# A change to a kernel

A Trainium2 kernel in raw Bass. Each change is traced through the code before it is run; then its result is given, and at the end why.

## The inputs

From the reference program:

~~~python
D_MODEL = 1024
BATCH = 1
SEQ = 128
DEPTH = 2
DEC_BATCH = 1
DEC_SEQ = 512
PAST_LEN = 128
GRID_W = 64
N_HEADS = 8
HEAD_DIM = 64
W_ATT = N_HEADS * HEAD_DIM
NA_ROWS = 8
NA_COLS = 16
NA_SPAN = 2 * NA_COLS
ROPE_BASE = 10000.0
Q_BLOCK = 128
W_CONV = 512
CONV_K = 31
W_POOL = 512
POOL_WINDOWS = (2, 4, 8, 16)
POOL_GROUP = W_POOL // len(POOL_WINDOWS)
W_SGU = 512
SGU_GROUPS = 4
SGU_GROUP_W = W_SGU // SGU_GROUPS
SGU_CHUNK = 128
N_BRANCH = 4
BRANCH_W = 512
N_EXPERTS = 16
EC_CAPACITY = 2
D_EXPERT = 1024
EPS = 1e-6
NEG_INF = -1e30
IN_SIZES = (W_ATT, W_ATT, W_ATT, 2 * W_CONV, W_POOL, W_SGU, W_SGU, N_BRANCH * D_MODEL)
D_IN = sum(IN_SIZES)
IN_SPLITS = tuple(int(s) for s in np.cumsum(IN_SIZES)[:-1])
kernel_name = "hybrid_diffusion_parallel_mixer_step"
_drawn_inputs = setup_inputs
def setup_inputs(seed: int = 0) -> dict:
    key = jax.random.key(seed)
    ks = iter(jax.random.split(key, 40))
    nrm = lambda shape, s: jax.random.normal(next(ks), shape, jnp.float32) * s
    D = D_MODEL
    return {
        'x_prompt': nrm((BATCH, SEQ, D), 1.0),
        'x_sample': nrm((DEC_BATCH, DEC_SEQ, D), 1.0),
        'cache_k': nrm((DEC_BATCH, DEPTH, N_HEADS, PAST_LEN, HEAD_DIM), 1.0),
        'cache_v': nrm((DEC_BATCH, DEPTH, N_HEADS, PAST_LEN, HEAD_DIM), 1.0),
        'c': nrm((DEC_BATCH, D), 1.0),
        'c_ctx': nrm((D,), 1.0),
        'w_ada': nrm((DEPTH, D, 6 * D), 0.5 * D ** -0.5),
        'b_ada': nrm((DEPTH, 6 * D), 0.02),
        'norm1_g': 1.0 + nrm((DEPTH, D), 0.02),
        'w_in': nrm((DEPTH, D, D_IN), D ** -0.5),
        'rpb': nrm((DEPTH, N_HEADS, 2 * NA_ROWS - 1, 2 * NA_COLS - 1), 0.1),
        'conv_w': nrm((DEPTH, CONV_K, W_CONV), CONV_K ** -0.5),
        'conv_b': nrm((DEPTH, W_CONV), 0.02),
        'conv_ln_g': 1.0 + nrm((DEPTH, W_CONV), 0.02),
        'conv_ln_b': nrm((DEPTH, W_CONV), 0.02),
        'pool_w': nrm((DEPTH, len(POOL_WINDOWS), POOL_GROUP, POOL_GROUP), POOL_GROUP ** -0.5),
        'pool_scale': 1.0 + nrm((DEPTH, W_POOL), 0.02),
        'sgu_ln_g': 1.0 + nrm((DEPTH, W_SGU), 0.02),
        'sgu_ln_b': nrm((DEPTH, W_SGU), 0.02),
        'sgu_w': nrm((DEPTH, SGU_GROUPS, SGU_CHUNK, SGU_CHUNK), SGU_CHUNK ** -0.5),
        'sgu_b': 1.0 + nrm((DEPTH, SGU_GROUPS, SGU_CHUNK), 0.02),
        'w_branch': nrm((DEPTH, N_BRANCH, BRANCH_W, D), BRANCH_W ** -0.5),
        'w_out': nrm((DEPTH, D, D), D ** -0.5),
        'norm2_g': 1.0 + nrm((DEPTH, D), 0.02),
        'w_router': nrm((DEPTH, D, N_EXPERTS), D ** -0.5),
        'w1': nrm((DEPTH, N_EXPERTS, D, D_EXPERT), D ** -0.5),
        'w3': nrm((DEPTH, N_EXPERTS, D, D_EXPERT), D ** -0.5),
        'w2': nrm((DEPTH, N_EXPERTS, D_EXPERT, D), D_EXPERT ** -0.5),
        'final_g': 1.0 + nrm((D,), 0.02),
    }
def setup_inputs(seed=0):
    import zlib
    import numpy as np
    out = dict(_drawn_inputs(seed))
    spreads = {}
    factors = {'cache_k': 3.915,
     'cache_v': 3.288,
     'norm1_g': 2.902,
     'rpb': 8.0,
     'conv_b': 7.116,
     'conv_ln_g': 8.0,
     'conv_ln_b': 21.395,
     'pool_scale': 8.0,
     'sgu_ln_g': 8.0,
     'sgu_ln_b': 8.0,
     'sgu_b': 8.0,
     'norm2_g': 6.863,
     'final_g': 7.448}
    for name, (base, spread) in spreads.items():
        noise = np.random.default_rng([zlib.crc32(name.encode()), seed]).standard_normal(out[name].shape)
        drawn = base * np.exp(spread * noise) if base else spread * noise
        out[name] = __import__('jax').numpy.asarray(drawn.astype(out[name].dtype))
    for name, factor in factors.items():
        out[name] = (out[name] * factor).astype(out[name].dtype)
    return out
~~~

## The kernel

This version passes the check below. Parts that the changes do not touch are left out, as marked.

~~~python
from contextlib import ExitStack
import numpy as np
import concourse.bass as bass
from concourse import mybir
F32 = mybir.dt.float32
U32 = mybir.dt.uint32
I32 = mybir.dt.int32
ALU = mybir.AluOpType
ACT = mybir.ActivationFunctionType
AX = mybir.AxisListType.X
P = 128
LAYERS = 2
D = 1024
# ... lines 14 to 17 left out
TT = TOK // P
# ... lines 19 to 30 left out
NE = 16
CAPL, CAPC = 2 * LAT // NE, 2 * CTX // NE
CAP = CAPL + CAPC
# ... lines 34 to 42 left out
ACT_CHUNKS = 2
WIDE = 48
# ... lines 45 to 56 stand in the diff
PROJ = 2 * len(PAIRED)
MIX_ORDER = []
GATE_PAIRS = KC // 2 * 4
HK = KC // 2
for _l in range(LAYERS):
    _order = [("ada", _n) for _n in range(ADA_EARLY[0])] if _l == 0 else []
    for _name in PHASES:
        _n = ada_phase(_l, _name)
        _order += [(_name, 0)] if (_l, _name) != (0, "conv0") else []
        _order += [("ada", _n)] if _n is not None else []
# ... lines 67 to 73 stand in the diff
PAIR_SLOTS = [(2, 0), (2, 0)]
SUM_SLOT = 1
ADA_SLOTS = (0, 1, 2, 0)
# ... lines 77 to 84 stand in the diff
        BLOCK_AT[l][block] = len(SLOT_OF)
    FILL_OF.append(SLOT_OF.count(slot))
    SLOT_OF.append(slot)
for _l in range(LAYERS):
    MIX_AT.append(len(SLOT_OF))
    for _n, _b in enumerate(MIX_ORDER[_l]):
        if _b[0] in PHASE_SLOT:
            _slot = PHASE_SLOT[_b[0]]
        elif _b[0] == "ada":
            _slot = ada_slot(_l, _b[1])
        else:
            _slot = SUM_SLOT if _b[0] == "sums" or _b == ("out", 0) else PAIR_SLOTS[_l][0 if _b[0] == "out" else _b[1] % 2]
        take(_slot, _l, _b)
    for _n, _b in enumerate(NEXT_ADA if _l == 0 else []):
        take(ADA_SLOTS[_n], 1, _b)
# ... lines 100 to 105 stand in the diff
    return k // 2 + 1 if (l, norm) == (0, 0) else 4 + 2 * l + norm
SQUARES = [("in", 0), ("conv", 0), ("mix", 0), ("in", 1), ("conv", 1), ("mix", 1), ("in", 2)]
# ... lines 108 to 130 left out
    at, out = 0, {}
# ... lines 132 to 145 left out
def step_kernel(nc, a):
    with ExitStack() as ctx:
# ... lines 148 to 165 left out
        small = sb("small", 112)
        PS = [ctx.enter_context(nc.psum_tensor(f"ps{i}", [P, 2, 512], F32)) for i in range(4)]
# ... lines 168 to 173 left out
        ones, ident, perm = con("ones", P), con("ident", P), con("perm", P)
        cosT, sinT = con("cos", LAT), con("sin", LAT)
        mod3 = mod[:, :].rearrange("p (c g) -> p c g", g=2)
# ... lines 177 to 185 left out
        vT = br_att
        first_block = region_x[:, 1024:5120]
# ... lines 188 to 193 stand in the diff
        psum_a = region_r[:, 4 * PLEN:5 * PLEN]
        psum_b = region_r[:, 5 * PLEN:6 * PLEN]
# ... lines 196 to 199 left out
        val = region_r[:, 2048:4608].rearrange("p (t c) -> p t c", t=TT)
# ... lines 201 to 265 left out
        index = region_r[0:NE, 1536:1536 + CAP].bitcast(I32)
# ... lines 267 to 286 left out
        S = {n: sem(n) for n in names}
# ... lines 288 to 294 left out
            def link(ins, name=own):
                eng.wait_ge(S[name], inc(ins, name))
# ... lines 297 to 302 left out
        def _(sp):
            def load(n, src):
                s = SLOT_OF[n]
                sp.wait_ge(slot_used[s], FILL_OF[n] + 1)
                sp.dma_start(slots[s][:, 0:src.shape[1]], src).then_inc(slot_loaded[s], 16)
# ... lines 308 to 310 left out
            for slot in range(len(slots)):
                sp.sem_inc(slot_used[slot], 1)
            for l in range(LAYERS):
# ... lines 314 to 319 left out
                def load_expert(n):
                    load(EXP_AT[l] + n, expert_block(n))
                whole = 0
                for n, (name, p) in enumerate(MIX_ORDER[l]):
                    if name == "sums":
                        continue
                    load(MIX_AT[l] + n, a["w_pair"][l, p] if name == "pair" else a[f"w_mix{l}"][whole])
# ... lines 327 to 334 left out
                if l == 0:
                    for n, b in enumerate(NEXT_ADA[:SLOTS]):
                        load(BLOCK_AT[1][b], a["w_ada"][n])
                for n in range(2, EXP_BLOCKS * NE):
                    if SLOT_OF[EXP_AT[l] + n] == SLOTS + 2:
                        need("ctx_out_done", 2)
                    load_expert(n)
# ... lines 342 to 347 stand in the diff
            sp.wait_ge(stored, 16 * KC)
            sp.wait_ge(kv_stored, 2 * 16 * LAYERS)
        @block.tensor
        def _(pe):
            pending = []
            def mm(*args, **kw):
# ... lines 354 to 365 left out
            def over_partitions(ps, total, ranges, done):
                for b, t0, t1 in ranges:
                    last = (pe.matmul if b else mm)(ps[:, b, 0:t1 - t0], ones, total[:, t0:t1], start=True, stop=True)
                last.then_inc(done, 1)
            def norm_sum(key):
                if key[0] == "mix":
                    pe.wait_ge(S["square_used"], ADD_AT[key] + KC - 1)
                    mm(PS[2][:, 0, :], ones, rstd[:, 0:LAT], start=True, stop=True).then_inc(S["norm_sum"], 1)
# ... lines 374 to 379 left out
                for step, (name, n, k) in enumerate((("sq_dve", 1, 5), ("sq_act", 3, 2), ("sq_pool", 1, 1), ("sq_sum", 1, 7))):
                    need(name, n)
                    for b, t0, t1 in columns("half"):
                        last = (pe.matmul if step else mm)(PS[1][:, b, 0:t1 - t0], ones, x_sq[:, k, t0:t1], start=step == 0, stop=step == 3)
# ... lines 384 to 388 left out
            def layer(l):
                need = needs(pe, l)
                block_at = BLOCK_AT[l]
# ... lines 392 to 395 left out
                def tile_slot():
                    n = tile[0]
                    tile[0] += 1
# ... lines 399 to 405 stand in the diff
                def project(w, m, split):
                    ps = tile_slot()
                    for k in range(KC):
                        if tile[0] == 1:
                            h_chunk("in", l, k)
                        for b, t0, t1 in columns(split):
                            args = dict(start=k == 0, stop=k == KC - 1)
# ... lines 413 to 422 stand in the diff
                            ps[32 * g:32 * (g + 1), 0, :], cond[:, 2 * k:2 * k + 32], w[:, k, :], start=k < 4,
                            stop=k >= 4, tile_position=(0, 32 * g))
                    last.then_inc(S["ada_rows"], 1)
                    read(BLOCK_AT[l]["ada", n])
                def ada_turn(l, n, ps, row):
                    pe.wait_ge(S["ada_row_in"], ADA_BLOCKS * l + n + 1)
# ... lines 429 to 439 stand in the diff
                    def quarter(n, m):
                        for k in (2 * n, 2 * n + 1):
                            if m == 0:
                                h_chunk("in", 0, k)
                            for b, t0, t1 in columns("group"):
                                last = mm(tiles[m][:, b, 0:t1 - t0], first_w[:, k, m * P:(m + 1) * P], h[:, k, t0:t1],
# ... lines 446 to 448 left out
                    def first_turn(n):
                        if n:
                            pe.wait_ge(S["ada_part_in"], n)
                        ada_turn(0, n, PS[3], ada_row)
                    pe.wait_ge(start_in, 16)
                    norm_sum(("in", 0))
                    ada_rows(0, 0, PS[3])
                    first_turn(0)
                    pe.wait_ge(first_in, 16)
                    for n in range(4):
                        quarter(n, 0)
                        if n < 3:
                            ada_rows(0, n + 1, PS[3])
                        quarter(n, 1)
# ... lines 463 to 468 stand in the diff
                        project(w, m, "group")
                    if m == 2:
                        ada_ps = tile_slot()
                        ada_beside_rows("conv0", ada_ps)
                ada_beside_turn("conv0", ada_ps)
                if l:
                    read(block_at["conv0", 0])
                w = weights(block_at["conv1", 0])
                for m in range(4):
                    project(w, m, "group")
                    if m == 1:
                        ada_ps = tile_slot()
                        ada_beside_rows("conv1", ada_ps)
                    if m == 2:
                        ada_beside_turn("conv1", ada_ps)
                read(block_at["conv1", 0])
                sums = block_at["sums", 0]
                left, right = slice(0, HALF), slice(HALF, TOK)
                def gate_step(bank, w, src, start):
                    for k in range(HK):
                        ins = (pe.matmul if k == HK - 1 else mm)(
# ... lines 490 to 492 left out
                def proj_pair(q, in_mid=None, in_late=None):
# ... lines 494 to 502 left out
                    else:
                        pe.wait_ge(S["ada_part_in"], ADA_BLOCKS * l + ADA_EARLY[l] + 2)
# ... lines 505 to 539 left out
                for q, phase in ((0, "pool"), (2, "u")):
                    proj_pair(q)
                    if phase == "pool":
                        need("conv_sig", 2 * BC)
                    ada_beside_rows(phase, PS[2])
                    proj_pair(q + 1, lambda: ada_beside_turn(phase, PS[2]))
                    read(block_at[phase, 0])
                w = weights(block_at["v", 0])
                for t in range(TT):
# ... lines 549 to 555 stand in the diff
                    last.then_inc(S["tile_done"], 1)
                    if t == 1:
                        ada_beside_rows("v", PS[3])
# ... lines 559 to 565 stand in the diff
                    conv_sum("conv_mean")
                def conv_variance():
# ... lines 568 to 585 left out
                def turn_values():
                    need("v_in", 2 * PAIRS)
                    for t in range(TT):
# ... lines 589 to 592 left out
                        for m in range(PAIRS):
                            last = pe.transpose(PS[3][:, t % 2, m * P:(m + 1) * P], vT[:, m, t * P:(t + 1) * P], ident)
# ... lines 595 to 635 left out
                def scores(u):
# ... lines 637 to 639 left out
                    else:
                        need("cache_in", 32)
                        need("sgu_ready", BC)
                        pe.wait_ge(S["ada_part_in"], ADA_BLOCKS * (l + 1))
# ... lines 644 to 828 left out
                def next_ada(*steps):
                    for step, n in steps:
# ... lines 831 to 834 left out
                        else:
                            pe.wait_ge(S["ada_part_in"], ADA_BLOCKS * (l + 1) + n)
# ... lines 837 to 851 left out
                def context_sum():
                    need("ctx_squared", 2)
                    for k in range(KC):
                        last = (mm if k < KC - 1 else pe.matmul)(
                            PS[2][:, 1, 0:CTX], ones, ctx_sq[:, k, :], start=k == 0, stop=k == KC - 1)
                    last.then_inc(S["ctx_norm_sum"], 1)
                def turn_tokens(first, rows, n, done):
                    for t in (range(LAT // P) if first else (LAT // P,)):
                        last = pe.transpose(PS[2][0:n, t // 4, (t % 4) * P:(t % 4 + 1) * P], rows(t), ident)
# ... lines 861 to 881 left out
                y_ps = PS[1][:, 0, 0:HC]
# ... lines 883 to 889 stand in the diff
                def expert_block(n, turns, ps, moving, done):
                    w = weights(EXP_AT[l] + n, turns)
                    for m in range(4):
                        for k in range(KC):
                            for at in range(0, P, WCOLS):
                                z = (m, k, at) == (3, KC - 1, P - WCOLS)
                                ins = (pe.matmul if z else mm)(
# ... lines 897 to 922 left out
                for b in range(LAST_BLOCKS):
# ... lines 924 to 930 stand in the diff
                layer(l)
        @block.scalar
        def _(sc):
# ... lines 934 to 946 left out
            def modulate(l, norm, chunks=range(KC)):
                at = KC * NORM_AT["mix" if norm else "in", l]
                for k in chunks:
                    sc.wait_ge(S["mod_ready"], mods(l, norm, k))
                    sc.wait_ge(S["xr_ready"], at + k + 1)
                    if k < ACT_CHUNKS:
                        sc.activation(h[:, k, LAT:TOK], h[:, k, LAT:TOK], ACT.Identity, scale=msc[:, norm, k, 1:2],
                                      bias=mod3[:, 24 * norm + k, 1:2])
                    sc.activation(h[:, k, 0:LAT], h[:, k, 0:LAT], ACT.Identity, scale=msc[:, norm, k, 0:1],
                                  bias=mod3[:, 24 * norm + k, 0:1]).then_inc(S["h_ready"], 1)
            def ada_rows_in(l, n, ps, row):
                sc.wait_ge(S["ada_rows"], ADA_BLOCKS * l + n + 1)
                sc.activation(row[:, n % 2, :], ps[:, 0, :], ACT.Copy).then_inc(S["ada_row_in"], 1)
            def ada_parts_in(l, n, ps):
                sc.wait_ge(S["ada_turned"], ADA_BLOCKS * l + n + 1)
                if l or n:
                    sc.wait_ge(S["mod_sum"], ADA_BLOCKS * l + n)
                sc.activation(ada_part, ps[:, 1, :].rearrange("p (m g c) -> p m g c", m=4, g=4)[:, :, :, 0:2],
                              ACT.Copy).then_inc(S["ada_part_in"], 1)
            def layer(l):
                need = needs(sc, l)
                def tile_of(phase, m):
# ... lines 969 to 977 stand in the diff
                        .then_inc(S["gate_copy"], 1)
# ... lines 979 to 997 left out
                if l == 0:
# ... lines 999 to 1002 left out
                    ada_rows_in(0, 0, PS[3], ada_row)
                    ada_parts_in(0, 0, PS[3])
                    for n in range(4):
                        modulate(0, 0, (2 * n, 2 * n + 1))
                        if n < 3:
                            ada_rows_in(0, n + 1, PS[3], ada_row)
                            ada_parts_in(0, n + 1, PS[3])
# ... lines 1010 to 1029 left out
                for q in (0, 1):
                    proj_in(q, (lambda: ada_parts_beside("pool", PS[2])) if q % 2 else None)
                    for m in range(2):
                        g, out = 2 * q + m, proj_tile(q, m)
                        sc.activation(zp[:, g, PPAD:PPAD + LAT], out[:, 0:LAT], ACT.Copy).then_inc(S["pool_in"], 1)
                        sc.activation(zp[:, g, PCTX:PCTX + CTX], out[:, LAT:TOK], ACT.Copy).then_inc(S["pool_in"], 1)
# ... lines 1036 to 1074 left out
                def by_group(q, m, dst, ctx_dst, scale, name):
                    out = proj_tile(q, m)
                    sc.activation(group_major(dst), in_rows(out[:, 0:LAT]), ACT.Copy, scale=scale).then_inc(S[name], 1)
                    sc.activation(ctx_dst, out[:, LAT:TOK], ACT.Copy, scale=scale).then_inc(S[name], 1)
# ... lines 1079 to 1130 left out
                def copy_turned(u, hb):
# ... lines 1132 to 1135 left out
                    if hb == 0:
                        sc.activation(sig[:, TOK:TOK + n * P], PS[2][:, 1, 0:n * P], ACT.Copy).then_inc(S["pt_ready"], 1)
# ... lines 1138 to 1141 left out
                    sc.activation(sq[:, 896:896 + n * P], PS[2][:, 1, 0:n * P], ACT.Copy).then_inc(S["pt_ready"], 1)
# ... lines 1143 to 1167 left out
                for p in range(GATE_PAIRS):
# ... lines 1169 to 1202 left out
                    if p == 0:
                        need("v_tok", TT)
                        sc.dma_start(a["new_v"][l], val[:, 4, :]).then_inc(kv_stored, 16)
# ... lines 1206 to 1213 left out
                def logit_rows_in(part):
                    need("logits", part)
                    b, t0, t1 = ((0, 0, LAT), (1, LAT, TOK))[part - 1]
                    sc.activation(logit_flat[:, t0:t1], PS[3][:, b, 0:t1 - t0], ACT.Copy).then_inc(S["logit_rows"], 1)
# ... lines 1218 to 1230 left out
                for k in range(KC):
                    sc.wait_ge(S["mod_ready"], mods(l, 1, k))
                    sc.wait_ge(S["xr_ready"], KC * NORM_AT["mix", l] + k + 1)
                    sc.activation(h[:, k, 0:LAT], h[:, k, 0:LAT], ACT.Identity, scale=msc[:, 1, k, 0:1],
                                  bias=mod3[:, 24 + k, 0:1]).then_inc(S["h_ready"], 1)
# ... lines 1236 to 1242 left out
                for k in range(4):
                    sc.activation(h[:, k, LAT:TOK], h[:, k, LAT:TOK], ACT.Identity, scale=msc[:, 1, k, 1:2],
                                  bias=mod3[:, 24 + k, 1:2]).then_inc(S["hc_act"], 1)
                next_ada(("rows", 0))
                logit_rows_in(2)
                if l + 1 < LAYERS:
# ... lines 1249 to 1253 left out
                take_slots(nc, sc, mybir.EngineType.Activation, index, 0, h, xs, CAPL, CAPL + 5).then_inc(S["xs_first"], 1)
# ... lines 1255 to 1259 left out
                def next_slots(e, c0, c1):
                    if e < NE:
                        return take_slots(nc, sc, mybir.EngineType.Activation, index, e, h, xs_next, c0, c1)
# ... lines 1263 to 1266 left out
                for e in range(1, NE):
                    if e < NE - 1:
                        need("xs_ready", e)
                        next_slots(e + 1, 0, CAP // 2)
                    silu(2 * e)
# ... lines 1272 to 1281 stand in the diff
        def _(v):
            link, inc = linker(v, "dve_step")
# ... lines 1284 to 1299 left out
            def first_modulation(n):
                v.wait_ge(S["mod_sum"], n + 1)
                for at in (2 * n, KC + 2 * n):
                    link(v.tensor_tensor(mod3[:, at:at + 2, :], mod3[:, at:at + 2, :],
                                         par("b_ada", 48)[:, at:at + 2].unsqueeze(2).broadcast_to([P, 2, 2]), ALU.add))
                link(v.scalar_tensor_tensor(msc[:, 0, 2 * n:2 * n + 2, :], mod3[:, KC + 2 * n:KC + 2 * n + 2, :], 1.0,
# ... lines 1306 to 1312 stand in the diff
                link(v.scalar_tensor_tensor(msc[:, norm], mod3[:, 24 * norm + 8:24 * norm + 16, :], 1.0,
                                            par(g, KC).unsqueeze(2).broadcast_to([P, KC, 2]), ALU.add, ALU.mult),
                     "mod_ready")
# ... lines 1316 to 1321 stand in the diff
                    normalised(0, 2)
# ... lines 1323 to 1342 left out
                def conv_input(c):
# ... lines 1344 to 1346 left out
                    ps, yp = PS[TILES.index(tile) % 3], ypad[:, c, :]
# ... lines 1348 to 1433 left out
                for t in range(TT):
                    need("v_turned", t + 1)
                    v.tensor_copy(val[:, t, :], PS[3][:, t % 2, :]).then_inc(S["v_tok"], 1)
# ... lines 1437 to 1631 left out
                take_slots(nc, v, mybir.EngineType.DVE, index, 0, h, xs, CAPL + 5, CAPL + 11).then_inc(S["xs_first"], 1)
                v.tensor_tensor(gates_laid, best.unsqueeze(1).broadcast_to([NE, NE, CAP]),
                                ident[0:NE, 0:NE].unsqueeze(2).broadcast_to([NE, NE, CAP]), ALU.mult).then_inc(S["gates_laid"], 1)
# ... lines 1635 to 1653 left out
                v.sem_inc(S["y_copied"], 1)
                for i in range(HALVES):
# ... lines 1656 to 1668 left out
                    if i == HALVES - 2 and l + 1 < LAYERS:
# ... lines 1670 to 1673 left out
                add_slots(nc, v, mybir.EngineType.DVE, index, NE - 2, x, y_gated, HELPED, CAP).then_inc(S["y_helped"], 1)
                copy_y(HALVES - 2)
                copy_y(HALVES - 1)
                need("y_scaled", HALVES)
                need("y_added", NE - 1)
# ... lines 1679 to 1684 stand in the diff
                link(v.tensor_tensor(x_sq[:, 7, :], x_sq[:, 7, :], x_sq[:, 6, :], ALU.add))
                need("sq_act", 4)
# ... lines 1687 to 1689 left out
                if l + 1 < LAYERS:
                    normalise(("in", l + 1), 4 * l + 5)
            for l in range(LAYERS):
                layer(l)
            inverse_root(("in", LAYERS), 4 * LAYERS + 1)
# ... lines 1695 to 1698 left out
        def _(g):
            link, inc = linker(g, "pool_step")
            def ada_sum(l, n, raw):
                g.wait_ge(S["ada_part_in"], ADA_BLOCKS * l + n + 1)
                link(g.tensor_tensor(ada_part[:, :, 0:2, :], ada_part[:, :, 0:2, :], ada_part[:, :, 2:4, :], ALU.add),
                     "ada_half")
                if n < 4:
                    at, by_pair = raw[:, 0:2 * KC, :].rearrange("p (s c) g -> p s c g", s=2)[:, :, 2 * n:2 * n + 2, :], \
                        ada_part.rearrange("p (s c) h g -> p s c h g", s=2)
                    g.tensor_tensor(at, by_pair[:, :, :, 0, :], by_pair[:, :, :, 1, :], ALU.add).then_inc(S["mod_sum"], 1)
                    return
                g.tensor_tensor(raw[:, 4 * n:4 * n + 4, :], ada_part[:, :, 0, :], ada_part[:, :, 1, :],
                                ALU.add).then_inc(S["mod_sum"], 1)
            def modulate_context(l, norm, chunks=range(KC)):
                at = KC * NORM_AT["mix" if norm else "in", l]
                for k in chunks:
                    if k < ACT_CHUNKS:
                        continue
                    g.wait_ge(S["mod_ready"], mods(l, norm, k))
                    g.wait_ge(S["xr_ready"], at + k + 1)
                    g.tensor_scalar(h[:, k, LAT:TOK], h[:, k, LAT:TOK], msc[:, norm, k, 1:2],
                                    mod3[:, 24 * norm + k, 1:2], ALU.mult, ALU.add).then_inc(S["hc_ready"], 1)
            def layer(l):
# ... lines 1722 to 1730 stand in the diff
                    modulate_context(l, 0)
                at_sums = BLOCK_AT[l]["sums", 0]
# ... lines 1733 to 1741 left out
                g.sem_inc(slot_loaded[SUM_SLOT], 16)
                def weight_sums(q):
                    if q < PROJ:
                        at, w, (sum1, sum2, sum4) = proj_block(l, q), proj_weights(l, q), proj_sums
                    else:
                        at, w, (sum1, sum2, sum4) = BLOCK_AT[l]["pair", q - PROJ], pair_weights(l, q - PROJ)[0], w_sums[l]
# ... lines 1748 to 1765 left out
                def pool_chunk(c):
# ... lines 1767 to 1778 left out
                    for e, (at, apart) in enumerate(((0, PCTX - PPAD), (LAT - 8, PCTX - PPAD - LAT + CTX))):
# ... lines 1780 to 1782 left out
                    n = PLEN - 2 * PPAD
# ... lines 1784 to 1816 stand in the diff
                    low, high = branch_in[n][:, 0:BK, :], branch_in[n][:, BK:BC, :]
                    def free(step):
# ... lines 1819 to 1849 left out
                for p in range(1, GATE_PAIRS):
# ... lines 1851 to 1853 left out
                    if p in (3, 6, 8):
                        head = 2 * (3, 6, 8).index(p) + 2
                        build_bias(head)
                        build_bias(head + 1)
                for k in range(4, KC):
                    g.wait_ge(S["mod_ready"], mods(l, 1, k))
                    need("xc_norm", 1)
                    g.tensor_scalar(h[:, k, LAT:TOK], h[:, k, LAT:TOK], msc[:, 1, k, 1:2],
                                    mod3[:, 24 + k, 1:2], ALU.mult, ALU.add).then_inc(S["hc_pool"], 1)
# ... lines 1863 to 1869 stand in the diff
                def add_rows(e):
# ... lines 1871 to 1877 left out
                    ins = add_slots(nc, g, mybir.EngineType.Pool, index, e, x, y_gated, 0, slots_here)
# ... lines 1879 to 1884 left out
            for l in range(LAYERS):
                layer(l)
def slot_columns(nc, which, index, e, c0, c1):
    for c in range(c0, c1, 8):
        n = min(8, c1 - c)
        _, at = nc.values_load_multi_w_load_instructions(
            index[e:e + 1, c:c + n], engines=(which,), min_val=0, max_val=TOK - 1,
# ... lines 1892 to 1894 left out
def add_slots(nc, eng, which, index, e, x, y_gated, c0, c1):
    for c, token in slot_columns(nc, which, index, e, c0, c1):
        last = eng.tensor_tensor(x[:, :, token], x[:, :, token], y_gated[e % 2][:, :, c:c + 1], ALU.add)
    return last
def take_slots(nc, eng, which, index, e, h, into, c0, c1):
    for c, token in slot_columns(nc, which, index, e, c0, c1):
        if which == mybir.EngineType.Activation:
            last = eng.activation(into[:, :, c:c + 1], h[:, :, token], ACT.Copy)
# ... lines 1903 to 1917 left out
def _constants():
# ... lines 1919 to 1947 left out
    for name, value in (("cos", np.tile(cos, (2, 1))), ("sin", np.tile(sin, (2, 1))), ("ident", np.eye(P)),
                        ("ones", np.ones((P, P))), ("perm", perm), ("mask", mask.reshape(P, -1)),
                        ("edge", np.broadcast_to(edge.reshape(1, -1), (P, 64)))):
# ... lines 1951 to 1958 left out
def _columns(v):
    return np.swapaxes(v.reshape(*v.shape[:-1], -1, P), -1, -2)
def kernel(**inputs):
    import concourse.bacc as bacc
    from concourse.bass_utils import run_bass_kernel_spmd as run
    i = {k: np.asarray(v) for k, v in inputs.items()}
    L = LAYERS
    tokens = np.concatenate([i["x_sample"][0], i["x_prompt"][0]], 0)
# ... lines 1967 to 1969 left out
    w_ada = i["w_ada"]
    first_two = w_ada[:, :, 0:2 * D].reshape(L, D, 2, 4, D // 4).transpose(0, 1, 3, 2, 4).reshape(L, D, 2 * D)
    ada, into = _blocks(np.concatenate([first_two, w_ada[:, :, 2 * D:]], -1)), _blocks(np.concatenate(parts, -1))
    at = {name: n for n, name in enumerate(PHASES)}
    gates = _blocks(w_in[:, :, 4096:], 2 * P).reshape(L, 4, 4, P, 2048)
    branches = np.stack([_blocks(i["w_branch"][:, n], 2 * P) for n in range(4)], 1)
    w_pair = np.concatenate([gates, branches], -1)[:, list(GATE_ORDER)].reshape(L, GATE_PAIRS, P, 3072)
    outs = _blocks(i["w_out"])
    def weight_block(l, name, n):
        if name in at:
# ... lines 1980 to 1986 stand in the diff
    w_exp = w_exp.reshape(L, HALVES + 2, 3, P, 4096)
    w_first, w_last = w_exp[:, 0:2, 0:2].reshape(L, FIRST_BLOCKS, P, 4096), w_exp[:, HALVES:, 2]
    w_exp = w_exp[:, 2:HALVES]
    params = np.zeros((L, P, NPAR), np.float32)
    row = lambda v: np.broadcast_to(v.reshape(L, 1, -1), (L, P, v[0].size))
# ... lines 1992 to 2003 left out
    wide = np.zeros((L, HEADS, 15, 31 + 2 * 24), np.float32)
    wide[..., 24:55] = i["rpb"]
    q = np.arange(P)
    qrow, qcol = (q // 8) % 8, (q // 64) * 8 + q % 8
    at_row = np.arange(ROWS)[None, :] - qrow[:, None] + 7
    at_col = np.arange(WIDE)[None, :] - 16 - qcol[:, None] + 15 + 24
    bias = wide[:, :, at_row[:, :, None], at_col[:, None, :]]
    arrays = {
        "x0": tokens.T.reshape(KC, P, TOK).transpose(1, 0, 2).reshape(P, -1),
        "cond": np.concatenate([np.stack([i["c"][0], i["c_ctx"]], -1).reshape(KC, P, 2).transpose(1, 0, 2)
                                .reshape(P, -1), np.zeros((P, 30), np.float32)], 1),
        "consts": consts, "params": params, "bias": bias,
        "w_conv0": weight_block(0, "conv0", 0), "w_mix0": w_mix[0], "w_mix1": w_mix[1], "w_ada": w_ada, "w_pair": w_pair, "w_exp": w_exp, "w_first": w_first, "w_last": w_last,
# ... lines 2017 to 2032 left out
~~~

## The check

Each version is built for the chip and then run in the instruction-level simulator with its race detector on. The run must end, and the outputs must be finite and agree with the reference within bounds. A version can fail by a data race, a semaphore race, a deadlock, NaN or inf, wrong values, a read of memory that it has not written, or a refusal by the build. The simulator fills memory that was never written with NaN and refuses most reads of bytes that still belong to an earlier tile. The race detector takes semaphore waits and drains, with what follows from them, as order. Queue order serves between TensorE's matmuls and transposes, except in the row-tile case below; on another engine it does not order a compute instruction's write after an earlier compute instruction's read, whatever the distance. It also counts as data races, when nothing orders them, two engines on one PSUM bank and 32-partition quadrant, reads included; two matmuls from different row tiles of one tiling mode into one bank and quadrant; and two Pool instructions in which different Q7 cores both read or both write the same 16 partitions, the cores being counted from each operand's start partition. A wait on an engine's compute instruction covers its earlier compute instructions. Most reads of SBUF or PSUM bytes last written under another tensor's name are refused, padding included.

## Change 1, to the kernel above

~~~diff
--- before.py
+++ after.py
@@ -45,12 +45,15 @@
 WCOLS = 64
 PIECE = 16384
 ADA_BLOCKS = 12
-ADA_EARLY = (4, 4)
+ADA_FIRST = 4
+ADA_EARLY = (4, 9)
 PHASES = ("conv0", "conv1", "pool", "u", "v", "q", "k", "val")
 GATE_ORDER = (2, 3, 1, 0)
 def ada_phase(l, phase):
     n = ADA_EARLY[l] + PHASES.index(phase)
     return n if n < ADA_BLOCKS else None
+def ada_before(l, phase):
+    return ADA_BLOCKS * l + min(ADA_EARLY[l] + PHASES.index(phase), ADA_BLOCKS)
 TILES = [("conv0", 0), ("conv0", 1), ("conv0", 2), ("ada", 4), ("conv0", 3), ("conv1", 0), ("conv1", 1), ("ada", 5),
          ("conv1", 2), ("conv1", 3)]
 PAIRED = ("pool", "u", "q", "k", "val")
@@ -67,7 +70,9 @@
     _order.insert(ADA_EARLY[0] if _l == 0 else 0, ("sums", 0))
     _order += [("pair", _p) for _p in range(GATE_PAIRS)]
     MIX_ORDER.append(_order + [("out", 0), ("out", 1)])
-NEXT_ADA = [("ada", _n) for _n in range(ADA_EARLY[1])]
+NEXT_ADA = [("ada", _n) for _n in range(ADA_FIRST)]
+TAIL_ADA = [("ada", _n) for _n in (5, 6, 4, 7, 8)]
+TAIL_SLOTS = (3, 4, 5, 1, 0)
 EXP_BLOCKS = 6
 FIRST_BLOCKS, LOOP_BLOCKS, LAST_BLOCKS = 4, 3 * (HALVES - 2), 2
 SLOT_OF, FILL_OF, MIX_AT, EXP_AT, BLOCK_AT = [], [], [], [], [{}, {}]
@@ -77,8 +82,10 @@
 EXP_SLOTS = [(3, 4, 5, 1, 2, 0), (3, 4, 0, 1, 5, 2)]
 PHASE_SLOT = dict(conv0=2, conv1=0, pool=2, u=0, v=2, q=0, k=2, val=0)
 def ada_slot(l, n):
-    if n < ADA_EARLY[0]:
+    if n < ADA_FIRST:
         return n % SLOTS
+    if l:
+        return {9: 0, 10: 2, 11: 0}[n]
     return 2 if (l, n) == (0, 4) else {5: 2, 6: 0, 7: 2, 8: 0, 9: 2, 10: 0, 11: 2}.get(n, 0)
 def take(slot, l=None, block=None):
     if block:
@@ -100,6 +107,8 @@
     EXP_AT.append(len(SLOT_OF))
     for _n in range(EXP_BLOCKS * NE):
         take(EXP_SLOTS[_l][_n % EXP_BLOCKS])
+    for _s, _b in zip(TAIL_SLOTS, TAIL_ADA if _l == 0 else []):
+        take(_s, 1, _b)
 def tile_count(phase, m):
     return m + 1 + {"conv0": 0, "conv1": 4, "v": 8}[phase]
 def mods(l, norm, k):
@@ -188,6 +197,9 @@
         ada_row = region_x[:, 0:1024].rearrange("p (b n) -> p b n", b=2)
         ada_row_next = region_r[:, 6016:7040].rearrange("p (b n) -> p b n", b=2)
         mod_next = sig[:, 0:96].rearrange("p (c g) -> p c g", g=2)
+        group_sum = small[:, 68:70]
+        def ada_summed(n):
+            return PS[2][:, 1, 8 * (n - ADA_FIRST):8 * (n - ADA_FIRST + 1)].rearrange("p (m g) -> p m g", g=2)
         ada_part = small[:, 80:112].rearrange("p (m g c) -> p m g c", m=4, g=4)
         zp = region_r[:, 0:4 * PLEN].rearrange("p (c t) -> p c t", c=BC)
         zp_flat = region_r[:, 0:4 * PLEN]
@@ -342,6 +354,8 @@
                     if (l, n) == (0, 2):
                         for at, b in enumerate(NEXT_ADA[SLOTS:], SLOTS):
                             load(BLOCK_AT[1][b], a["w_ada"][at])
+                for at, b in enumerate(TAIL_ADA if l == 0 else [], ADA_FIRST):
+                    load(BLOCK_AT[1][b], a["w_ada"][at])
             for k in range(KC):
                 sp.wait_ge(out_ready, k + 1)
                 sp.dma_start(a["y"][:, k, :], h[:, k, :]).then_inc(stored, 16)
@@ -399,7 +413,7 @@
                     if n >= 3:
                         name, m = TILES[n - 3]
                         if name == "ada":
-                            pe.wait_ge(S["ada_part_in"], ADA_BLOCKS * l + m + 1)
+                            pe.wait_ge(S["ada_part_in"], ADA_BLOCKS * l + ADA_EARLY[l] + m - 3)
                         else:
                             need(*evacuated(name, m))
                     return PS[n % 3]
@@ -413,10 +427,10 @@
                             at = (ps[:, b, 0:t1 - t0], w[:, k, m * P:(m + 1) * P], h[:, k, t0:t1])
                             last = (pe.matmul if (k, b) == (KC - 1, 1) else mm)(*at, **args)
                     last.then_inc(S["tile_done"], 1)
-                def ada_rows(l, n, ps):
+                def ada_rows(l, n, ps, copied="ada_part_in"):
                     w = weights(BLOCK_AT[l]["ada", n])
                     if n >= 2:
-                        pe.wait_ge(S["ada_part_in"], ADA_BLOCKS * l + n - 1)
+                        pe.wait_ge(S[copied], ADA_BLOCKS * l + n - 1)
                     for k in range(KC):
                         g = k % 4
                         last = (pe.matmul if k == KC - 1 else mm)(
@@ -429,11 +443,19 @@
                     for m in range(4):
                         last = pe.transpose(ps[:, 1, m * P:(m + 1) * P], row[:, n % 2, m * P:(m + 1) * P], ident)
                     last.then_inc(S["ada_turned"], 1)
+                def ada_group_sums(l, n):
+                    pe.wait_ge(S["ada_row_in"], ADA_BLOCKS * l + n + 1)
+                    for m in range(4):
+                        last = (mm if m < 3 else pe.matmul)(ada_summed(n)[:, m, :], ada_row_next[:, n % 2, m * P:(m + 1) * P], group_sum,
+                                         start=True, stop=True)
+                    last.then_inc(S["ada_turned"], 1)
                 def ada_beside_rows(phase, ps):
-                    pe.wait_ge(S["ada_part_in"], ADA_BLOCKS * l + ada_phase(l, phase))
-                    ada_rows(l, ada_phase(l, phase), ps)
+                    if ada_phase(l, phase) is not None:
+                        pe.wait_ge(S["ada_part_in"], ada_before(l, phase))
+                        ada_rows(l, ada_phase(l, phase), ps)
                 def ada_beside_turn(phase, ps):
-                    ada_turn(l, ada_phase(l, phase), ps, ada_row)
+                    if ada_phase(l, phase) is not None:
+                        ada_turn(l, ada_phase(l, phase), ps, ada_row)
                 if l == 0:
                     tiles = [tile_slot() for _ in range(3)]
                     first_w = first_block.rearrange("p (k n) -> p k n", k=KC)
@@ -463,6 +485,8 @@
                         if n < 3:
                             first_turn(n + 1)
                         quarter(n, 2)
+                if l:
+                    pe.wait_ge(S["ada_part_in"], ADA_BLOCKS * l + ADA_EARLY[l])
                 w = first_w if l == 0 else weights(block_at["conv0", 0])
                 for m in range(4):
                     if l or m == 3:
@@ -549,7 +573,7 @@
                     if t >= 2:
                         need("zv_ready", t - 1)
                     else:
-                        pe.wait_ge(S["ada_part_in"], ADA_BLOCKS * l + ada_phase(l, "v"))
+                        pe.wait_ge(S["ada_part_in"], ada_before(l, "v"))
                     for k in range(KC):
                         last = (pe.matmul if k == KC - 1 else mm)(
                             PS[2][:, t % 2, :], h[:, k, t * P:(t + 1) * P], w[:, k, :], start=k == 0, stop=k == KC - 1)
@@ -559,7 +583,7 @@
                     if t == 2:
                         ada_beside_turn("v", PS[3])
                 read(block_at["v", 0])
-                pe.wait_ge(S["ada_part_in"], ADA_BLOCKS * l + ada_phase(l, "v") + 1)
+                pe.wait_ge(S["ada_part_in"], ada_before(l, "q"))
                 def conv_average():
                     need("conv_summed", 1)
                     need("pool_ready", 2 * BC)
@@ -883,7 +907,7 @@
                 def spread_gates():
                     need("gates_laid", 1)
                     if l + 1 < LAYERS:
-                        pe.wait_ge(S["ada_part_in"], ADA_BLOCKS * (l + 1) + ADA_EARLY[l + 1])
+                        pe.wait_ge(S["ada_part_in"], ADA_BLOCKS * (l + 1) + ADA_FIRST)
                     for ps, e, n in GATE_BANKS:
                         last = pe.matmul(ps, ones[0:NE, :], sq[0:NE, e * CAP:(e + n) * CAP], start=True, stop=True)
                     last.then_inc(S["gates_wide"], 1)
@@ -924,7 +948,19 @@
                     need("y_copied", HALVES - 1 + b)
                     need("act_ready", HALVES)
                     expert_block(FIRST_BLOCKS + LOOP_BLOCKS + b, 0, y_ps, act, "y_done")
+                def tail_rows(*blocks):
+                    for n in blocks if l + 1 < LAYERS else ():
+                        ada_rows(l + 1, n, PS[2 + n % 2], "ada_row_in")
+                def tail_sums(*blocks):
+                    for n in blocks if l + 1 < LAYERS else ():
+                        ada_group_sums(l + 1, n)
+                tail_rows(4, 5)
+                tail_sums(4)
+                tail_rows(6)
+                tail_sums(5, 6)
                 norm_sum(("in", l + 1))
+                tail_rows(7, 8)
+                tail_sums(7, 8)
                 assert not pending
             pe.wait_ge(cond_ready, 1)
             for l in range(LAYERS):
@@ -969,9 +1005,11 @@
                     need("tile_done", tile_count(phase, m))
                     return PS[2][:, m % 2, :] if phase == "v" else PS[TILES.index((phase, m)) % 3]
                 def ada_rows_beside(phase, ps):
-                    ada_rows_in(l, ada_phase(l, phase), ps, ada_row)
+                    if ada_phase(l, phase) is not None:
+                        ada_rows_in(l, ada_phase(l, phase), ps, ada_row)
                 def ada_parts_beside(phase, ps):
-                    ada_parts_in(l, ada_phase(l, phase), ps)
+                    if ada_phase(l, phase) is not None:
+                        ada_parts_in(l, ada_phase(l, phase), ps)
                 def proj_copy(q, step, bank, m, half):
                     need("gate_step", 7 * q + step)
                     sc.activation(tile_out[m][:, half * HALF:(half + 1) * HALF], bank[:, 0:HALF], ACT.Copy)\
@@ -1272,10 +1310,26 @@
                     if e < NE - 1:
                         next_slots(e + 1, CAP // 2, CAP).then_inc(S["xs_parked"], 1)
                     silu(2 * e + 1)
+                def tail_rows_in(*blocks):
+                    for n in blocks if l + 1 < LAYERS else ():
+                        ada_rows_in(l + 1, n, PS[2 + n % 2], ada_row_next)
+                def tail_sums_in(*blocks):
+                    for n in blocks if l + 1 < LAYERS else ():
+                        at = ADA_BLOCKS * (l + 1) + n + 1
+                        sc.wait_ge(S["ada_turned"], at)
+                        sc.activation(mod3[:, 4 * n:4 * n + 4, :], ada_summed(n), ACT.Copy).then_inc(S["ada_part_in"], 1)
+                        sc.wait_ge(S["ada_part_in"], at)
+                        sc.sem_inc(S["mod_sum"], 1)
+                tail_rows_in(4, 5)
+                tail_sums_in(4)
+                tail_rows_in(6)
+                tail_sums_in(5, 6)
                 need("x_ready", 2)
                 for k in range(5):
                     sc.activation(x_sq[:, k, :], x[:, k, :], ACT.Square).then_inc(S["sq_act"], 1)
                 root(3 * l + 4, rstd[:, 0:TOK])
+                tail_rows_in(7, 8)
+                tail_sums_in(7, 8)
             for l in range(LAYERS):
                 layer(l)
         @block.vector
@@ -1306,7 +1360,7 @@
                                             par("g1", KC)[:, 2 * n:2 * n + 2].unsqueeze(2).broadcast_to([P, 2, 2]),
                                             ALU.add, ALU.mult), "mod_ready")
             def modulation(l, norm, g, raw):
-                n0, n1 = (0, 4 * ADA_EARLY[l]) if norm == 0 else (4 * ADA_EARLY[l], 48)
+                n0, n1 = (0, 4 * ADA_FIRST) if norm == 0 else (4 * ADA_FIRST, 48)
                 v.wait_ge(S["mod_sum"], ADA_BLOCKS * l + n1 // 4)
                 link(v.tensor_tensor(mod3[:, n0:n1, :], raw[:, n0:n1, :],
                                      par("b_ada", 48)[:, n0:n1].unsqueeze(2).broadcast_to([P, n1 - n0, 2]), ALU.add))
@@ -1316,6 +1370,8 @@
             def layer(l):
                 need = needs(v, l)
                 if l == 0:
+                    v.wait_ge(start_in, 16)
+                    link(v.tensor_reduce(group_sum, ident.rearrange("p (g j) -> p j g", g=4)[:, 0:2, :], AX, ALU.add))
                     for k in range(1, KC):
                         add_square(("in", 0), k, TOK)
                     inverse_root(("in", 0), 1)
@@ -1679,6 +1735,8 @@
                 need("y_helped", 1)
                 add_slots(nc, v, mybir.EngineType.DVE, index, NE - 1, x, y_gated, CAP // 2, CAP).then_inc(S["x_ready"], 1)
                 need("x_ready", 2)
+                if l + 1 < LAYERS:
+                    v.wait_ge(S["ada_rows"], ADA_BLOCKS * (l + 1) + 5)
                 for k in (5, 6, 7):
                     v.tensor_tensor(x_sq[:, k, :], x[:, k, :], x[:, k, :], ALU.mult).then_inc(S["sq_dve"], 1)
                 need("sq_dve", 3)
@@ -1722,9 +1780,10 @@
                 need = needs(g, l)
                 if l:
                     g.wait_ge(S["x_ready"], l * PER_LAYER["x_ready"])
+                    g.wait_ge(S["ada_rows"], ADA_BLOCKS * l + 7)
                 link(g.memset(ypad, 0.0))
                 g.memset(zp, 0.0).then_inc(S["pads_zero"], 1)
-                for n in range(ADA_EARLY[0] if l == 0 else 0):
+                for n in range(ADA_FIRST if l == 0 else 0):
                     ada_sum(l, n, mod3)
                     modulate_context(0, 0, (2 * n, 2 * n + 1))
                 if l:
@@ -1784,33 +1843,36 @@
                     link(g.tensor_scalar(src[:, off:off + n], src[:, off:off + n], 1.0 / w, None, ALU.mult))
                     link(g.tensor_tensor(zp[:, c, PPAD:PPAD + n], src[:, off:off + n], zp[:, c, PPAD:PPAD + n],
                                          ALU.subtract), "pool_d")
-                ada_sum(l, 4, mod3)
-                ada_sum(l, 5, mod3)
+                def ada_beside_sum(phase):
+                    if ada_phase(l, phase) is not None:
+                        ada_sum(l, ada_phase(l, phase), mod3)
+                ada_beside_sum("conv0")
+                ada_beside_sum("conv1")
                 weight_sums(0)
                 weight_sums(1)
                 g.wait_ge(consts_in, 16)
                 pool_chunk(0)
                 weight_sums(2)
-                ada_sum(l, 6, mod3)
+                ada_beside_sum("pool")
                 pool_chunk(1)
                 weight_sums(3)
                 pool_chunk(2)
-                ada_sum(l, 7, mod3)
+                ada_beside_sum("u")
                 pool_chunk(3)
-                ada_sum(l, 8, mod3)
+                ada_beside_sum("v")
                 weight_sums(4)
                 need("tile_done", 13)
                 need("h_sum", 4)
                 g.tensor_tensor(h_low[:, :, right], h_high[:, :, right], h_low[:, :, right], ALU.subtract)\
                     .then_inc(S["h_third"], 1)
                 weight_sums(5)
-                ada_sum(l, 9, mod3)
+                ada_beside_sum("q")
                 weight_sums(6)
                 weight_sums(7)
-                ada_sum(l, 10, mod3)
+                ada_beside_sum("k")
                 weight_sums(8)
                 weight_sums(9)
-                ada_sum(l, 11, mod3)
+                ada_beside_sum("val")
                 def branch_terms(p):
                     n, old = GATE_ORDER[p // 4], 7 * (p - 4)
                     need(*{0: ("o_ready", 2 * PAIRS), 1: ("conv_ready", BC), 3: ("sgu_ready", BC)}[n])
@@ -1863,7 +1925,7 @@
                 for r in range(CAPL // 8):
                     need("index_ready", r + 1)
                     last = take_slots(nc, g, mybir.EngineType.Pool, index, 0, h, xs, 8 * r, 8 * r + 8)
-                    if l + 1 < LAYERS and r % 2 and r // 2 < ADA_EARLY[l + 1]:
+                    if l + 1 < LAYERS and r % 2 and r // 2 < ADA_FIRST:
                         ada_sum(l + 1, r // 2, mod_next)
                 need("index_ready", 9)
                 take_slots(nc, g, mybir.EngineType.Pool, index, 0, h, xs, CAPL + 11, CAP).then_inc(S["xs_first"], 1)
@@ -1980,7 +2042,7 @@
             return into[l, at[name]]
         return {"ada": ada, "out": outs}[name][l, n]
     w_mix = [np.stack([weight_block(l, *b) for b in MIX_ORDER[l] if b[0] not in ("sums", "pair")]) for l in range(L)]
-    w_ada = np.stack([weight_block(1, *b) for b in NEXT_ADA])
+    w_ada = np.stack([weight_block(1, *b) for b in NEXT_ADA + TAIL_ADA])
     w1, w3, w2 = (_blocks(i[name]) for name in ("w1", "w3", "w2"))
     zero = np.zeros_like(w2[:, :1])
     w_exp = np.stack([np.concatenate([w1, zero], 1), np.concatenate([w3, zero], 1), np.concatenate([zero, w2], 1)], 3)
~~~

### Trace

**Step 1. The diff by hunk.**
- Constants: `ADA_FIRST = 4`, `ADA_EARLY = (4, 9)`, and `ada_before`. Layer 1 now has ada blocks 0..8 done before its phases, with 9, 10, 11 at conv0, conv1, pool.
- `NEXT_ADA` holds 0..3. `TAIL_ADA` is 5, 6, 4, 7, 8 in slots 3, 4, 5, 1, 0. `take` appends them after the layer-0 experts.
- New names: `group_sum = small[:, 68:70]`, and `ada_summed(n)`, which is PS[2] half 1, columns 8(n-4) to 8(n-3).
- SP: five more loads.
- PE: `tile_slot` wait index, `copied` argument, `ada_group_sums`, guards for absent blocks, a layer-1 wait, the `v` and `q` waits, the `spread_gates` bound, and the tail calls around `norm_sum`.
- ACT: guards, `tail_rows_in`, `tail_sums_in` (writes mod3, increments ada_part_in and mod_sum).
- DVE: modulation bounds, the `group_sum` reduce, a wait on ada_rows 17 before x_sq.
- Pool: a wait on ada_rows 19 before the memsets, and `ada_beside_sum` guards.
- Host: `w_ada` stacks nine blocks.

**Step 2. Does the load order match the host array?** `NEXT_ADA + TAIL_ADA` puts 5, 6, 4, 7, 8 at indices 4..8. SP loads `enumerate(TAIL_ADA ..., ADA_FIRST)`, which gives the same indices. `zip(TAIL_SLOTS, TAIL_ADA)` takes slots in that order. `load` waits for `slot_used[s] >= FILL_OF[n] + 1`, so a slot is refilled only after its use. PE takes 4 before 5, while SP loads 5, 6, 4. SP needs only the expert reads of slots 3, 4, 5, which precede the tail on PE. No cycle arises.

**Step 3. Is `group_sum` the right matrix?** `ident.rearrange("p (g j) -> p j g", g=4)[:, 0:2, :]` reduced over g gives 1 where p % 32 == j for j = 0, 1. `ada_rows` puts group g in partitions 32g to 32g+31, whose rows 0 and 1 are the two conditions. The matmul gives out[c, j] = the sum over g of row[32g+j, c], which is what the transpose and two Pool adds gave. K = 128, M = 128, N = 2, with both operands in SBUF and the output in PSUM, is legal. The reduce waits for `start_in`, which PE also waits for before using `ident`. Other users of small columns 68 and 69 are not visible, so nothing is concluded there.

**Step 4. Counts.** Layer 0 makes 12 of each ada count, and blocks 0..3 of the next layer bring 16. Tail `ada_rows` and `ada_row_in` run 17..21 and `ada_turned` 17..21. ACT raises `ada_part_in` and `mod_sum` to 17..21. Layer 1 then waits for 12 + 9 = 21 before its first tile. Its conv0 block waits for `ada_before` = 21, and block 9's tile user waits for 12 + 9 + 4 - 3 = 22, which is block 9's copy. Conv1's is 23. For `v` and `q`, the min gives 24 = 12 + 12. The counts agree.

**Step 5. Row buffers and half 0 of the banks.** `tail_rows(4, 5)` writes PS[2] half 0 and PS[3] half 0. Row 6 returns to PS[2] half 0 after `ada_row_in >= 12 + 6 - 1 = 17`, which is ACT's copy of block 4. Row 7 waits for 18 and row 8 for 19, each the copy from the bank being reused. In SBUF, `ada_row_next[:, 0]` is rewritten for 6 only after ACT waited for `ada_turned >= 17`. For 7 the wait was 18, and for 8 it was 19. These are closed.

**Step 6. Half 1 of PS[2].** The tensor is `[P, 2, 512]` F32, so half 1 is one 2 KiB bank. Every `ada_summed(n)` for n = 4..8 lies in it: columns 0:8, 8:16, 16:24, 24:32, 32:40. The page "PSUM — Partial Sum Buffer" of the Trainium skill says that TensorE writing and ScalarE reading one bank and quadrant collide even at disjoint columns. Hence each ACT read must be ordered against the next PE write.

First pair: can sums 5 write while block 4's sums are read? PE waits for `ada_row_in >= 12 + 5 + 1 = 18`. ACT's sequence is rows 4 (17), rows 5 (18), the wait for `ada_turned` 17, the read of columns 0:8, then rows 6 (19). The value 18 comes before the read. `tail_rows(6)` stands between on PE, but its wait is only 17, and its weight wait concerns SP. This pair is unordered.

**Step 7. The middle pair, by hand.** PE runs `tail_sums(5, 6)`. Sums 5 makes four matmuls and raises `ada_turned` to 18. Sums 6 then waits for `ada_row_in >= 19`, ACT's copy of row 6. ACT makes that copy before it enters `tail_sums_in(5, 6)`, where it waits for `ada_turned >= 18` and runs `sc.activation(mod3[:, 20:24, :], ada_summed(5), ...)`. That read lies after 19 in ACT's order, so PE's wait cannot cover it. ACT's wait for 18 covers sums 5 only. The read of columns 8:16 and PE's writes of columns 16:24 share bank and all four quadrants with nothing between them. The increment of 19 does order the block 4 read before sums 6, but not the block 5 read.

**Step 8. The last pair.** `tail_sums(7, 8)` waits for `ada_row_in` 20 and 21. Both are raised by `tail_rows_in(7, 8)` before either of ACT's sum reads. When `ada_turned` reaches 20, ACT reads columns 24:32 and PE may already write 32:40. The same fault occurs a third time. The `sc.wait_ge(S["ada_part_in"], at)` after the read holds only ACT; no PE instruction in the tail waits for `ada_part_in`, because `copied` was set to `"ada_row_in"`. PE's wait for 21 at the start of layer 1 comes too late.

**Step 9. Remaining places.** mod3 columns 16:36 are written by ACT with no shared write from the Pool, whose blocks 0..3 go to `mod_next`. The mod_sum increment follows ACT's own completed copy. The Pool memsets wait for rows 6, the last of slots 3 to 5, and DVE's x_sq waits for row 4. How those regions overlap is left out. `norm_sum` for "in" in the tail uses PS[1] as printed, away from PS[2]. Guards on PE, ACT and Pool use the same `ada_phase` test, so no wait for an absent layer-1 block remains among the printed lines.

**Step 10. Weighing.** The values would be right if every access were serialised, and no deadlock is seen. The PE write of `ada_summed(6)` against ACT's read of `ada_summed(5)` lacks order on every schedule, as does 8 against 7, and 5 against 4 also lacks it. The forecast is that the race detector reports a PSUM bank conflict in the tail of layer 0.

Verdict before the run: it fails with a data race (chance of passing: 5 in 100).

### Result

The version failed with a data race.

~~~text
PsumBankConflict: PSUM bank conflict (core 0): Activation READ(ps2) and the earlier PE WRITE(ps2) both use PSUM bank 5, partitions 0-31, and nothing orders them: the earlier instruction is PE instruction #8035 and engine Activation is only synchronized with PE instructions through #8024.
Prior Instruction I-4145 :  PE Matmult out=[dt.float32@ps2_set+524:[[1024, 128], [1, 2]]] in=[dt.float32@small_set+68:[[112, 128], [1, 2]], dt.float32@region_r_set+6784:[[7168, 128], [1, 128]]] start_tensor_calc=True stop_tensor_calc=True tile_size=(128, 128) tile_position=(0, 0) 
Current Instruction I-17172 : ACT Activation wait:S[ada_turned]>=17 out=[dt.float32@mod_set+32:[[96, 128], [1, 8]]] in=[dt.float32@ps2_set+512:[[1024, 128], [1, 8]], 0, 1, 0] func=ActivationFunctionType.Copy  update:S[ada_part_in]++1
~~~

## Trying a fix

Step 6 found this pair. Bank 5 is PS[2] half 1: ps2_set+524, m = 2 of block 5, is PE #8035's write, and +512 is block 4's sum, read by ACT's I-17172, covered only through #8024. Steps 7 and 8 name the same missing order for 6 and 8.

~~~diff
--- before.py
+++ after.py
@@ -445,4 +445,5 @@
                     last.then_inc(S["ada_turned"], 1)
                 def ada_group_sums(l, n):
+                    pe.wait_ge(S["ada_part_in"], ADA_BLOCKS * l + n)
                     pe.wait_ge(S["ada_row_in"], ADA_BLOCKS * l + n + 1)
                     for m in range(4):
~~~

The new wait asks for 16 to 20 before blocks 4 to 8, each the count raised by the previous block's read, so every later write to bank 5 follows it. ACT needs only ada_turned of that previous block to supply the count, and its row copies between need rows already issued, so no cycle appears. The remaining risk is a hidden fault in the regions under slots 3 to 5, small columns 68:70 or the layer 1 start, which rest on left-out lines. Chance of passing: 66 in 100.

The patched version passed the check.

The pass confirms that the wait orders bank 5 for all three pairs; it was not run on a chip. It cures the fault and gives up only the overlap of one block's sums with ACT's read of the previous block's. For block 4 the wait is redundant: `spread_gates` already waits for 16. There "ACT needs only ada_turned of that previous block" is false: `ada_parts_in` also waits for `mod_sum`.

## Why change 1 failed

The deciding rule is in the message and in the skill page on PSUM: two engines on one bank and quadrant collide, even at disjoint columns. Before the change, the waits on `ada_part_in` in `ada_beside_rows` and `first_turn` held PE until ACT had read the previous turned block. The tail calls neither. `copied="ada_row_in"` also takes `ada_part_in` out of `ada_rows`, but the count there covers only the read of block n - 2: it would have ordered block 4's read before sums 5, because `tail_rows(6)` comes first, and would have left 5 against 6 and 7 against 8 open. On a chip (not run), an overlap would raise `PSUM_COLLISION` and mostly return wrong data, by that page.

The trace in hindsight. The forecast was right. Step 6 decided it, naming the reported pair; steps 7 and 8 found the same gap twice more, and they hold. The patched version has neither further fault, since each block's sums now wait for the previous block's read. Its pass also settles for the checker the doubts left on left-out lines: other users of small columns 68 and 69 (step 3) and the region overlaps (step 9).

To carry over. When several small PSUM results are packed into one bank and the same quadrants as disjoint columns, check that each read by another engine is ordered against the next TensorE write. Either the write waits, directly or through other waits, for something that shows the read complete, or the read waits for that write too. A wait for an earlier copy on the reading engine does not give this order.
